# A change to a kernel

A Trainium2 kernel in raw Bass. Each change is traced through the code before it is run; then its result is given, and at the end why.

## The inputs

From the reference program:

~~~python
D_MODEL = 1024
BATCH = 1
SEQ = 256
DEPTH = 2
HEAD_DIM = 64
MOBA_HEADS = 8
MOBA_BLOCK = 256
MOBA_TOPK = 3
SB_HEADS = 8
MLA_HEADS = 8
MLA_Q_LORA = 256
MLA_KV_LORA = 128
MLA_NOPE = 64
MLA_ROPE = 32
MLA_V = 64
MLA_QK = MLA_NOPE + MLA_ROPE
ROPE_THETA = 500000.0
PARTIAL_ROT = HEAD_DIM // 4
Q_BLOCK = 128
D_FF = 2816
N_BRANCH = 3
BRANCH_W = 512
N_SUB = 3
EPS = 1e-6
MOBA_W = MOBA_HEADS * HEAD_DIM
SB_W = SB_HEADS * HEAD_DIM
SPLIT_1 = 3 * MOBA_W
SPLIT_2 = SPLIT_1 + 3 * SB_W
SPLIT_3 = SPLIT_2 + MLA_Q_LORA
SPLIT_4 = SPLIT_3 + MLA_KV_LORA
SPLIT_5 = SPLIT_4 + MLA_ROPE
N_IN = SPLIT_5 + N_BRANCH * D_MODEL
ROPE_THETA_2 = 10000.0
NORM_EPS = 1e-6
BIG = 1e9
NSA_HEADS = 8
NSA_KV_GROUPS = 2
NSA_HEADS_PER_GROUP = NSA_HEADS // NSA_KV_GROUPS
CMP_BLOCK = 32
CMP_STRIDE = 16
CMP_HIDDEN = 256
SLC_BLOCK = 64
SLC_TOPK = 16
WINDOW = 512
NSA_WIDTH = NSA_HEADS * HEAD_DIM
NSA_KV_WIDTH = NSA_KV_GROUPS * HEAD_DIM
DIFF_HEADS = 4
DIFF_QK_WIDTH = DIFF_HEADS * 2 * HEAD_DIM
def setup_inputs(seed=0):
    out = dict(first_inputs(seed))
    for name, value in second_inputs(seed + 1).items():
        if name != "x":
            out[name + "_2"] = value
    return out
def setup_inputs(seed=0):
    import zlib
    import numpy as np
    out = dict(_drawn_inputs(seed))
    spreads = {}
    factors = {'mla_q_norm': 4.281,
     'cmp_pos_k_2': 25.289,
     'cmp_k_w2_2': 2.675,
     'cmp_pos_v_2': 5.178,
     'diff_lq1_2': 4.712,
     'diff_lk1_2': 8.0,
     'diff_lq2_2': 3.483,
     'diff_lk2_2': 8.0,
     'diff_subln_2': 4.208,
     'sgu_norm_2': 8.0,
     'b_merge_2': 8.0,
     'sgu_b_2': 3.443,
     'ffn_norm_2': 2.92}
    for name, (base, spread) in spreads.items():
        noise = np.random.default_rng([zlib.crc32(name.encode()), seed]).standard_normal(out[name].shape)
        drawn = base * np.exp(spread * noise) if base else spread * noise
        out[name] = __import__('jax').numpy.asarray(drawn.astype(out[name].dtype))
    for name, factor in factors.items():
        out[name] = (out[name] * factor).astype(out[name].dtype)
    return out
~~~

## The kernel

This version passes the check below. Parts that the changes do not touch are left out, as marked.

~~~python
import math
from collections import Counter
from contextlib import ExitStack, contextmanager
import numpy as np
import concourse.bass as bass
from concourse import mybir
F32 = mybir.dt.float32
F32R = mybir.dt.float32r
I32 = mybir.dt.int32
ALU = mybir.AluOpType
ACT = mybir.ActivationFunctionType
AX = mybir.AxisListType
P = 128
S = 256
D = 1024
KD = D // P
DEPTH = 2
# ... lines 18 to 21 left out
TW = 2048
RING = 3
# ... lines 24 to 27 left out
C_CMP, N_CMP = 32, (S - 32) // 16 + 1
G = 2
# ... lines 30 to 35 left out
ADA_PER_SUB = 24
ADA_UNITS = DEPTH * 3 * ADA_PER_SUB
CONSTS = {}
# ... lines 39 to 43 left out
N_CONST = _at
N_MATRICES = CONSTS["invf"][0]
# ... lines 46 to 65 left out
N_LOADS = 2
# ... lines 67 to 98 left out
    "tile_used": 75, "ug_ready": 1, "vq_ready": 1, "vr_ready": 1, "vs_ready": 1, "vsum_ready": 1, "wt_ready":
# ... lines 100 to 106 left out
            "raw_full2": 2, "sil_ready": 2, "tile_used": 6}
# ... lines 108 to 111 left out
        self.eng, self.sems, self.n, self.loops = eng, sems, Counter(), []
# ... lines 113 to 118 left out
    def counts(self, name):
        self.n[name] += 1
        return self.sems[name], UNIT.get(name, 1)
    def next(self, name, k=1):
        self.n[name] += k
        return self.sems[name], self.value(name, self.n[name])
    def nth(self, name, n):
        assert n >= 1, (name, n)
        return self.sems[name], self.value(name, n)
    @contextmanager
    def layer(self, per):
        before = Counter(self.n)
# ... lines 131 to 136 left out
        before = Counter(self.n)
# ... lines 138 to 146 left out
def build(nc, w, ada, xin, cin, posin, const_in, block1_in, par1_in, block2_in, norms2_in, final_in, out):
    ctx = ExitStack()
    with ctx:
        def sb(name, shape, dt=F32):
            return ctx.enter_context(nc.sbuf_tensor(name, [P] + list(shape), dt))
        raw = sb("raw", [RING, TW])
        whi = sb("whi", [RING, TW], F32R)
# ... lines 154 to 156 left out
        hhi, hlo = hx[:, 0, :, :], hx[:, 1, :, :]
# ... lines 158 to 161 left out
        ff = sb("ff", [4, S])
        adat = sb("adat", [2, D])
        cact = sb("cact", [D])
        merged = sb("merged", [KD, S])
        set_a = sb("set_a", [20, S])
        set_b = sb("set_b", [12, S])
# ... lines 168 to 172 left out
        tables2 = sb("tables2", [2, S])
        const = sb("const", [N_CONST])
        blk = sb("blk", [max(N_BLOCK1, N_BLOCK2)])
# ... lines 176 to 178 left out
        x_sums = sb("x_sums", [2, 2])
        part = sb("part", [4])
        r_res = sb("r_res", [2])
        r_x = sb("r_x", [2])
        modc = sb("modc", [3, 24])
        modf = sb("modf", [3, 24])
# ... lines 185 to 193 left out
        gate_b = sb("gate_b", [24])
        idle = sb("idle", [384], F32R)
        spare = sb("spare", [1])
        ps = ctx.enter_context(nc.psum_tensor("ps", [P, 8, 512], F32))
        def c(name, rows=P):
            a, b = CONSTS[name]
            return const[0:rows, a:b]
# ... lines 201 to 206 left out
        def p1(layer, name, i=0, n=None):
            a, b = (layer * N_PAR1 + at for at in PAR1[name])
            return par1_all[:, a + i:a + i + n] if n else par1_all[:, a:b]
        sq = set_a[:, 0:8, :]
        res = set_a[:, 0:8, :].rearrange("p (t c) s -> p t (c s)", t=2)
        unit_x = set_a[:, 8:16, :].rearrange("p (t c) s -> p t (c s)", t=2)
        g_row = set_b[:, 4:8, :].rearrange("p c s -> p (c s)")
# ... lines 214 to 219 stand in the diff
        ident = c("ident")
        stat = ps[:, 6, :].rearrange("p (c s) -> p c s", c=2)
        names = ["raw_full0", "raw_full1", "raw_full2", "hi_ready", "lo_ready", "tile_used",
# ... lines 223 to 237 left out
        sems = {n: ctx.enter_context(nc.semaphore(n)) for n in names}
        s_load = ctx.enter_context(nc.semaphore("s_load"))
# ... lines 240 to 245 stand in the diff
        s_blk1 = ctx.enter_context(nc.semaphore("s_blk1"))
        s_blk2 = ctx.enter_context(nc.semaphore("s_blk2"))
        s_fnorm = ctx.enter_context(nc.semaphore("s_fnorm"))
        s_final = ctx.enter_context(nc.semaphore("s_final"))
        s_out = ctx.enter_context(nc.semaphore("s_out"))
# ... lines 251 to 271 left out
        pos_in = bufC[:, 0, 0:S].bitcast(I32)
# ... lines 273 to 304 left out
        early = adat[:, :, :].rearrange("p a (c s) -> p (a c) s", s=S)
        late = cact[:, :].rearrange("p (c s) -> p c s", s=S)
# ... lines 307 to 318 stand in the diff
                self.q, self.k, self.units, self.scale = q, k, units, scale
                self.turns, self.values, self.pair_units = turns, values, pair_units
# ... lines 321 to 333 left out
        diff = Instance(q_sb, k_sb, 8, HD ** -0.5, 4, lambda u, kb: vb[:, kb, 128 * u:128 * u + 128], 1,
                        lambda u: (0, 128), False, fused=True)
# ... lines 336 to 350 stand in the diff
                    .then_inc(sems[f"raw_full{j}"], 16)
            def load_ffn(first):
                with sp.Fori(0, NJ) as turn:
                    for j in range(RING):
                        sp.wait_ge(sems["lo_ready"], first + turn * RING + j + 1)
                        load(first + turn * RING + (RING + j), j)
            def load_mixer(first, tiles, beside):
                for k in range(tiles):
                    sp.wait_ge(sems["lo_ready"], first + k + 1)
                    load(first + (k + RING), k % RING)
                    beside(k)
            def exchange(dst, src, heads, half, ready):
                for head in heads:
                    for a, b in ((head, head + half), (head + half, head)):
                        sp.dma_start(dst[a:a + half], src[b:b + half]).then_inc(sems[ready], 16)
            def taken(n):
                sp.wait_ge(*T.nth("pj_out", T.n["pj_out"] + n))
# ... lines 368 to 406 left out
            at = DEPTH * B1_TILES + (DEPTH - 1) * B2_TILES
# ... lines 408 to 410 left out
                    sp.wait_ge(sems["lo_ready"], turn * RING + (at + MIX2_TILES + j + 1))
                    load(turn * RING + (at + MIX2_TILES + RING + j), j)
            for i in (0, 1, 3):
                t, at = i // 2, slice(i % 2 * 512, i % 2 * 512 + 512)
# ... lines 415 to 418 left out
        def _(pe):
# ... lines 420 to 422 left out
            fresh_h = [False]
            value_banks = [None, None]
            def blocks(out_ap, pairs, start=True, stop=True, skip=False):
                last = None
                for i, (sh, sl, mh, ml) in enumerate(pairs):
                    first, end = i == 0, i == len(pairs) - 1
# ... lines 429 to 455 left out
                last.then_inc(*T.counts("tile_used"))
# ... lines 457 to 490 left out
                chunk(bank, slot, 1).then_inc(*T.counts("tile_used"))
# ... lines 492 to 503 left out
            def values_lower():
# ... lines 505 to 508 left out
                last.then_inc(*T.counts("tile_used"))
            def values_upper():
                slot = tile()
                for t in range(2):
                    value_rows(slot, value_banks[t], t, 1).then_inc(*T.counts("tile_used" if t else "part_ready"))
            def project(kind):
# ... lines 515 to 518 left out
                bank = open_fill()
                last = features(bank, slot) if kind == "features" else tokens(bank, slot)
                last.then_inc(*T.counts("tile_used"))
# ... lines 522 to 534 stand in the diff
            def gate_row(i):
                pe.wait_ge(*T.next("gcol_ready"))
                for m in range(KD):
# ... lines 538 to 540 left out
            def wait_h(n):
                pe.wait_ge(*T.next("h_ready", n))
# ... lines 543 to 558 left out
            def turn(ins, u):
# ... lines 560 to 565 left out
                src = bufB[:, 0 if ins.fused else u % 2, :]
# ... lines 567 to 582 left out
            def weigh(ins, u, ready, before=lambda u: None):
# ... lines 584 to 586 left out
                units = (u, u + 1)
                o = [ps[a:b, 3, 0:S] for a, b in (ins.rows(i) for i in units)]
                first = ins.pair_units == 2 or u % 4 == 0
                for i in range(2):
                    emit = before(units[i])
                    if emit:
                        emit(o[i])
                        first = False
# ... lines 595 to 672 left out
                last.then_inc(*T.counts("tile_used"))
# ... lines 674 to 687 left out
                    rows(slot, 0, c_, 1).then_inc(*T.counts("tile_used"))
# ... lines 689 to 696 left out
                    rows(slot, 1, c_, 1).then_inc(*T.counts("tile_used"))
# ... lines 698 to 700 left out
            def wide(bank, slot, k, i, first):
                mm(ps[:, bank + i, :].rearrange("p (a s) -> p a s", a=2),
                   whi[:, slot, k * 256 + i * P:k * 256 + (i + 1) * P], hx[:, :, k, :], start=first, stop=False)
            def narrow(bank, slot, k, i, end):
                return mm(ps[:, bank + i, 0:S], wlo[:, slot, k * 256 + i * P:k * 256 + (i + 1) * P], hhi[:, k, :],
                          start=False, stop=end)
            def features_fresh(bank):
                slot = tile()
                for k in range(KD):
                    pe.wait_ge(*T.next("h_ready"))
# ... lines 711 to 715 left out
            def features_wide(bank):
                slot = T.n["lo_ready"] % RING
                pe.wait_ge(*T.nth("hi_ready", T.n["lo_ready"] + 1))
# ... lines 719 to 721 left out
                pe.wait_ge(*T.next("lo_ready"))
# ... lines 723 to 726 left out
            def gate_up():
                n = T.n["g_chunks"]
                T.n["g_chunks"] += 1
                for bank, summed in ((4, "ga_ready"), (6, "ua_ready")):
# ... lines 731 to 736 stand in the diff
                if gate is not None:
                    gate_row(gate)
                for c_, t in ((0, 0), (1, 0), (0, 1), (1, 1)):
                        last = blocks(ps[:, 2 * t + c_, :],
                                      [(yhi[:, parity, cc, t * P:(t + 1) * P], ylo[:, parity, cc, t * P:(t + 1) * P],
                                        whi[:, slot, cc * D + c_ * 512:cc * D + (c_ + 1) * 512],
                                        wlo[:, slot, cc * D + c_ * 512:cc * D + (c_ + 1) * 512]) for cc in range(2)],
                                      start=first, stop=end, skip=True)
# ... lines 745 to 752 stand in the diff
                    for parity in (1, 0):
                        gate_up()
                        down(parity)
                gate_up()
                down(1)
                down(0, end=True, gate=gate)
                if not more:
                    return
                keep_busy(28, 7)
                turn_rows()
# ... lines 763 to 775 stand in the diff
                    for i in range(4):
                        project("features")
# ... lines 778 to 792 left out
                    features(open_fill(), slot, width=128, chunks=1).then_inc(*T.counts("tile_used"))
# ... lines 794 to 804 left out
                                .then_inc(*T.counts("tile_used"))
# ... lines 806 to 827 left out
                                last.then_inc(*T.counts("tile_used" if i == 3 else "part_ready"))
# ... lines 829 to 845 left out
                                last.then_inc(*T.counts("tile_used" if t == 1 else "part_ready"))
# ... lines 847 to 888 left out
                        tokens(open_fill(), slot).then_inc(*T.counts("tile_used"))
                    slot = tile()
                    features(open_fill(), slot, width=128, chunks=1).then_inc(*T.counts("tile_used"))
# ... lines 892 to 909 left out
                            last.then_inc(*T.counts("tile_used"))
# ... lines 911 to 1027 left out
        def _(act):
            T = Tally(act, sems)
            A = nc.scalar.activation
            def split_high():
                k = T.n["hi_ready"]
                slot = k % RING
                act.wait_ge(*T.next(f"raw_full{slot}"))
                if k - (RING - 1) >= 1:
                    act.wait_ge(*T.nth("tile_used", k - (RING - 1)))
                A(whi[:, slot, :], raw[:, slot, :], ACT.Copy).then_inc(*T.counts("hi_ready"))
            def split_ahead():
                if T.n["hi_ready"] < T.n["tile_used"] + RING:
                    split_high()
            def tile_done(wait=True):
                split_ahead()
                if wait:
                    act.wait_ge(*T.next("tile_used"))
                else:
                    T.n["tile_used"] += 1
# ... lines 1047 to 1056 left out
                act.wait_ge(*T.nth("tile_used", T.n["tile_used"]))
# ... lines 1058 to 1073 left out
            def side(c_):
                return slice(512 * c_, 512 * c_ + 512)
            def add_square(src, t, c_, sums):
                return A(res[:, t, side(c_)], src, ACT.Square, accum_out=sums[:, t, c_:c_ + 1])
            def first_half(sums, t, col):
                act.drain()
                A(part[:, col:col + 1], sums[:, t, 0:1], ACT.Identity, bias=c("eps"), scale=1.0 / D)
            def row_root(sums, t, col, dst, ready, after=None):
                act.drain()
                if after:
                    act.wait_ge(*T.next(after))
                A(part[:, col:col + 1], sums[:, t, 1:2], ACT.Ln, bias=part[:, col:col + 1], scale=1.0 / D)
                act.drain()
                A(dst[:, t:t + 1], part[:, col:col + 1], ACT.Exp, scale=-0.5).then_inc(*ready)
# ... lines 1088 to 1096 left out
            def unit_rows(order, more=True):
# ... lines 1098 to 1105 left out
                A(unit_x[:, 1, side(0)], x[:, 1, side(0)], ACT.Copy, scale=r_x[:, 1:2]).then_inc(*T.counts("u1_ready"))
# ... lines 1107 to 1122 left out
            def sublayer_begin(gain, shift=None, new_gain=True):
                if new_gain:
                    act.wait_ge(*T.next("mods_ready"))
                for m in range(KD):
                    if m % 2 == 0:
                        act.wait_ge(*T.next("tr_ready"))
                    src = ps[:, H_BANK[m // 2], m % 2 * S:(m % 2 + 1) * S]
                    if shift is None:
                        A(hhi[:, m, :], src, ACT.Copy, scale=gain[:, m:m + 1]).then_inc(*T.counts("t2_ready"))
                        continue
# ... lines 1133 to 1138 stand in the diff
                A(dst, ps[:, 3, 0:S], ACT.Copy).then_inc(*T.counts("yhi_ready"))
            def exps(ins, u, t0):
                act.wait_ge(*T.next("sm_ready"))
                if u >= 2:
                    act.wait_ge(*T.nth("t_ready", t0 + (u // 2 if ins.fused else u - 1)))
                for i, (a, b) in enumerate(((0, 128), (128, 384))):
                    last = A(bufB[:, u % 2, a:b], bufA[:, u % 2, a:b], ACT.Exp, bias=nmax[:, u % 2, i:i + 1],
                             scale=-1.0, accum_out=esum[:, u % 2, i:i + 1])
                last.then_inc(*T.counts("e_ready"))
            def turned(ins, u, o0):
# ... lines 1149 to 1152 left out
                A(bufC[:, u % 2, :], ps[:, bank, 0:384], ACT.Copy).then_inc(*T.counts("pt_ready"))
# ... lines 1154 to 1199 left out
            def gate(i, columns, later):
# ... lines 1201 to 1205 left out
                for j in range(2):
                    last = A(gs[:, 2 * i + j, :], bank[:, j * S:(j + 1) * S], ACT.Identity if later else ACT.Tanh,
                             scale=0.5, bias=columns[:, j:j + 1])
                last.then_inc(*T.counts("pj_out"))
            def gate_into(dst, n, half, i, free):
# ... lines 1211 to 1214 left out
                for j in range(2):
                    last = A(dst[:, 2 * i + j, :], bank[:, j * S:(j + 1) * S], ACT.Tanh, scale=0.5,
                             bias=gate_b[:, c0 + j:c0 + j + 1])
# ... lines 1218 to 1244 left out
            def output_projection(plain):
                tile_done(False)
                tile_done(False)
                split_ahead()
                sublayer_end(plain, ACROSS, ("bank_done", "tile_used", "bank_done", "tile_used"), split_ahead)
# ... lines 1250 to 1256 stand in the diff
                        act.wait_ge(*T.nth("gu_free", T.n["sil_ready"]))
                    A(gate_sum, ps[:, 4:6, S:2 * S], ACT.Copy).then_inc(*T.counts("gb_ready"))
                    split_ahead()
                    act.wait_ge(*T.next("ga_ready"))
                    A(gate_sum, gate_sum, ACT.Silu).then_inc(*T.counts("sil_ready"))
                    act.wait_ge(*T.next("tile_used"))
                    A(up_sum, ps[:, 6:8, S:2 * S], ACT.Copy).then_inc(*T.counts("ub_ready"))
                gate_up()
                gate_up()
                tile_done(False)
                with T.loop((NJ - 3) // 2, FFN_BODY):
# ... lines 1268 to 1312 stand in the diff
                        take(set_a[:, 2 * i:2 * i + 2, :])
                    tile_done(False)
# ... lines 1315 to 1333 left out
                    A(cq_raw[:, 2, :], taken()[:, 0:S], ACT.Copy).then_inc(*T.counts("pj_out"))
# ... lines 1335 to 1532 left out
        def _(v):
# ... lines 1534 to 1542 left out
            def split_low():
                slot = T.n["lo_ready"] % RING
                v.wait_ge(*T.next("hi_ready"))
                tt(wlo[:, slot, :], raw[:, slot, :], whi[:, slot, :].bitcast(F32), ALU.subtract)\
                    .then_inc(*T.counts("lo_ready"))
            def tile_done(wait=True):
                if T.n["lo_ready"] < T.n["tile_used"] + RING:
                    split_low()
                if wait:
                    v.wait_ge(*T.next("tile_used"))
                else:
                    T.n["tile_used"] += 1
# ... lines 1555 to 1559 left out
            def shift_scale(layer, s):
                v.drain()
                tt(modf[:, s, 0:16], modc[:, s, 0:16], p1(layer, "ada_b", 24 * s, 16), ALU.add)
                v.drain()
                stt(out=modf[:, s, 8:16], in0=modf[:, s, 8:16], scalar=1.0, in1=p1(layer, "norm_pre", 8 * s, 8),
                    op0=ALU.add, op1=ALU.mult)
                v.drain()
            def gate_of(layer, s, weight):
                v.drain()
                tt(modf[:, s, 16:24], modc[:, s, 16:24], p1(layer, "ada_b", 24 * s + 16, 8), ALU.add)
                v.drain()
                stt(out=modf[:, s, 16:24], in0=modf[:, s, 16:24], scalar=1.0, in1=p1(layer, "norm_post", 8 * s, 8),
                    op0=ALU.add, op1=ALU.mult)
                if weight != 1.0:
                    v.drain()
                    ts(modf[:, s, 16:24], modf[:, s, 16:24], weight, None, ALU.mult)
                v.drain()
            def root():
                v.wait_ge(*T.next("rstd_ready"))
            def side(c_):
                return slice(512 * c_, 512 * c_ + 512)
# ... lines 1581 to 1640 left out
            def sublayer_begin(gain=None):
                for m in range(KD):
                    if gain is not None:
                        if m % 2 == 0:
                            v.wait_ge(*T.next("t2_ready", 2))
                        stt(out=hlo[:, m, :], in0=ps[:, H_BANK[m // 2], m % 2 * S:(m % 2 + 1) * S],
                            scalar=gain[:, m:m + 1], in1=hhi[:, m, :].bitcast(F32), op0=ALU.mult,
                            op1=ALU.subtract).then_inc(*T.counts("h_ready"))
                        continue
                    v.wait_ge(*T.next("t2_ready"))
                    if m < HI_BY_SCALAR:
                        nc.vector.tensor_copy(hhi[:, m, :], h32[:, m, :])
                        v.drain()
                    tt(hlo[:, m, :], h32[:, m, :], hhi[:, m, :].bitcast(F32), ALU.subtract)\
                        .then_inc(*T.counts("h_ready"))
                split_low()
            def new_gain():
                v.nop().then_inc(*T.counts("mods_ready"))
            def new_gate():
                v.nop().then_inc(*T.counts("gcol_ready"))
# ... lines 1661 to 1781 left out
            def output_projection(plain, after=lambda: None):
# ... lines 1783 to 1787 left out
                split_low()
                sublayer_end(plain, ACROSS, ("bank_done", "tile_used", "bank_done", "tile_used"))
# ... lines 1790 to 1796 stand in the diff
                    if own is not None:
                        ada_unit(modc[:, 2, own + i:own + i + 1])
                    elif ada_units == 3:
                        ada_unit(adac[:, i:i + 1])
                def ada(step, turn=None, count=ada_units):
                    def units():
# ... lines 1803 to 1805 left out
                        at = 16 + 3 * step if ada_units == 3 else 2 * (step - 2)
                        if turn is not None:
                            at = turn * (2 * ada_units) + at
                        nc.vector.tensor_copy(modulations[:, bass.ds(at, count)], adac[:, 0:count])
                        v.drain()
# ... lines 1811 to 1821 stand in the diff
                    tt(up_sum, up_sum, ps[:, 6:8, 0:S], ALU.add).then_inc(*T.counts("ua_ready"))
                    v.drain()
                    v.wait_ge(*T.next("sil_ready"))
                    tt(a32, gate_sum, up_sum, ALU.mult).then_inc(*T.counts("gu_free"))
                    v.drain()
                    parity = chunk[0] % 2
                    chunk[0] += 1
                    nc.vector.tensor_copy(yhi[:, parity, 0:2, :], a32)
                    v.drain()
# ... lines 1831 to 1842 stand in the diff
                extra = {3: ADA_BESIDE_1, 2: ADA_BESIDE_2, 0: {}}[ada_units]
                with T.loop((NJ - 3) // 2, {**FFN_BODY, **extra}) as turn:
                    for i in range(2):
# ... lines 1846 to 1850 left out
                last_tile_done(more)
                T.n["tile_used"] += 1
                ada(10, count=2)
# ... lines 1854 to 1867 stand in the diff
                r = tables2[:, i, :]
                stt(out=r, in0=kf, scalar=-PI2[0], in1=ang, op0=ALU.mult, op1=ALU.add)
# ... lines 1870 to 1874 left out
                if i == 0:
                    ts(r, r, math.pi / 2, None, ALU.add)
                else:
# ... lines 1878 to 1904 stand in the diff
                    def rope_moba(i):
                        x_ = set_a[:, 2 * i:2 * i + 2, :]
# ... lines 1907 to 1954 left out
                            if T.n["lo_ready"] < T.n["tile_used"] + RING:
# ... lines 1956 to 1976 left out
                    if layer == DEPTH - 1:
                        v.nop().then_inc(sems["block1_over"], 1)
# ... lines 1979 to 1993 left out
                    more = layer < DEPTH - 1
                    def last_gate():
                        gate_of(layer, 2, 0.5)
                        new_gate()
                        if more:
# ... lines 1999 to 2005 stand in the diff
                    sublayer_begin(norms2_all[:, 16 * layer:16 * layer + 8])
                    v.wait_ge(s_blk2, layer * 16 + 16)
                    ts(gate_b[:, 0:24], c2("b_merge"), 0.5, None, ALU.mult)
                    def rope_copy(i):
# ... lines 2010 to 2014 left out
                        tt(turned, turned, scaled, ALU.add).then_inc(*T.counts("rope_done"))
# ... lines 2016 to 2030 left out
                    for kind in range(2):
                        pos = c2("pos")[:, 16 * kind:16 * kind + 16]
                        for g in range(G):
                            for half in range(2):
                                src = x2[:, kind, g, 16 * half:16 * half + 240].rearrange("p (n c) -> p c n", c=16)
                                dst = xb32[kind].rearrange("p (c g n) -> p c g n", g=G, n=N_CMP)[:, 8 * half:8 * half + 8, g, :]
# ... lines 2037 to 2146 left out
                    tt(set_b[:, 0:4, :], set_b[:, 0:4, :], u_act, ALU.mult).then_inc(*T.counts("gh_pre"))
# ... lines 2148 to 2165 left out
        @block.gpsimd
        def _(g):
# ... lines 2168 to 2175 stand in the diff
            g.dma_start(tables[:, :, :], block1_in[:, N_BLOCK1:N_BLOCK1 + 4 * S]
                        .rearrange("p (a s) -> p a s", a=4)).then_inc(s_blk1, 16)
            g.dma_start(blk[:, 0:N_BLOCK1], block1_in[:, 0:N_BLOCK1]).then_inc(s_blk1, 16)
            with g.Fori(0, (ADA_UNITS - 16) // 2 - 1) as turn:
                for i in range(2):
                    g.wait_ge(sems["ada_used"], turn * 2 + i + 1)
                    g.dma_start(adat[:, i, :], ada[bass.ds(turn * 2 + (18 + i), 1), :, :]
                                .rearrange("a p n -> p (a n)")).then_inc(sems[f"ada_full{i}"], 16)
            g.wait_ge(sems["block1_over"], 1)
            for l in range(DEPTH):
                if l:
                    g.wait_ge(sems["mix_done"], l)
                g.dma_start(blk[:, 0:N_BLOCK2], block2_in[l]).then_inc(s_blk2, 16)
                g.wait_ge(s_blk2, 16 * (l + 1))
                wt = c2("sgu_wT").rearrange("p (g t) -> p g t", g=4)
                g.affine_select(out=wt, in_=wt, compare_op=ALU.is_ge, fill=0.0, base=0, pattern=[[0, 4], [1, P]],
                                channel_multiplier=-1).then_inc(sems["wt_ready"], 1)
            g.wait_ge(sems["mix_done"], DEPTH)
            g.dma_start(final_row, final_in.partition_broadcast(P)).then_inc(s_fnorm, 16)
PI2 = (6.28125, 2029.0 / 2 ** 20, 2 * math.pi - 6.28125 - 2029.0 / 2 ** 20)
ROUND = 1.5 * 2.0 ** 23
def constants():
# ... lines 2198 to 2220 left out
    def rotation(n_rot, size, start):
        h = n_rot // 2
        fr = np.power(f(500000.0), -np.arange(0, n_rot, 2, dtype=f) / f(n_rot)).astype(f)
        ang = (np.arange(S, dtype=f)[:, None] * fr[None, :]).astype(f)
# ... lines 2225 to 2250 left out
def weight_tiles(inp):
# ... lines 2252 to 2256 left out
    def ffn(wg, wu, wd):
        def down(j):
            put(slab(wd[256 * j:256 * j + 256], 0, D))
        for j in range(NJ):
            put(slab(wg, 256 * j))
            put(slab(wu, 256 * j))
            if j >= 1:
                down(j - 1)
        down(NJ - 1)
# ... lines 2266 to 2295 left out
        last = inp["mix_w_branch"][l, 2]
# ... lines 2297 to 2303 left out
    for l in range(DEPTH):
# ... lines 2305 to 2313 left out
        def gate(b, half, i):
# ... lines 2315 to 2349 left out
    const, block1 = constants()
    ada = inp["ada_w"].reshape(DEPTH, D, 3 * ADA_PER_SUB, P).transpose(0, 2, 3, 1).reshape(ADA_UNITS, P, D)
# ... lines 2352 to 2383 left out
~~~

## The check

Each version is built for the chip and then run in the instruction-level simulator with its race detector on. The run must end, and the outputs must be finite and agree with the reference within bounds. A version can fail by a data race, a semaphore race, a deadlock, NaN or inf, wrong values, a read of memory that it has not written, or a refusal by the build. The simulator fills memory that was never written with NaN and refuses most reads of bytes that still belong to an earlier tile.

## Change 1, to the kernel above

~~~diff
--- before.py
+++ after.py
@@ -214,6 +214,7 @@
         h32 = merged
         HI_BY_SCALAR = 5
         H_BANK = (6, 7, 0, 1)
+        FIRST_H_BANK = (0, 1, 2, 3)
         ACROSS = ((0, 0), (1, 0), (0, 1), (1, 1))
         ALONG = ((0, 0), (0, 1), (1, 0), (1, 1))
         final_row = adat[:, 0, :]
@@ -240,6 +241,7 @@
         s_x = ctx.enter_context(nc.semaphore("s_x"))
         s_first = [ctx.enter_context(nc.semaphore(f"s_first{i}")) for i in range(16)]
         s_c = ctx.enter_context(nc.semaphore("s_c"))
+        s_base = ctx.enter_context(nc.semaphore("s_base"))
         s_idle = ctx.enter_context(nc.semaphore("s_idle"))
         s_const = ctx.enter_context(nc.semaphore("s_const"))
         s_pos = ctx.enter_context(nc.semaphore("s_pos"))
@@ -307,12 +309,13 @@
         def gates_at(n, half):
             return early[:, 4 * half:4 * half + 4, :] if n == 1 else late if (n, half) == (2, 1) else gs
         cmpl = bufB[:, 0, 0:240]
-        first_ada = [raw[:, 1 + i // 2, (i % 2) * D:(i % 2 + 1) * D] for i in range(4)]
+        first_ada = [raw[:, i // 2, i % 2 * D:(i % 2 + 1) * D] for i in range(6)]
         first_ada += [t.rearrange("p a s -> p (a s)") for t in
-                      (set_b[:, 0:4, :], set_b[:, 4:8, :], set_b[:, 8:12, :], set_a[:, 16:20, :],
-                       merged[:, 0:4, :], merged[:, 4:8, :], ff[:, :, :])]
-        first_ada += [adat[:, 0, :], adat[:, 1, :]]
-        first_ada += [first_ada[2], first_ada[3], first_ada[4]]
+                      (set_b[:, 0:4, :], set_b[:, 4:8, :], set_b[:, 8:12, :], set_a[:, 0:4, :], set_a[:, 4:8, :],
+                       set_a[:, 16:20, :], ff[:, :, :])]
+        first_ada += [adat[:, 0, :], adat[:, 1, :], blk[:, 0:D]]
+        def first_unit(i):
+            return i // 2 + 8 * (i % 2)
         class Instance:
             def __init__(self, q, k, units, scale, turns, values, pair_units, rows, double_turn, fused=False,
                          halves=True):
@@ -336,15 +339,10 @@
         @block.sync
         def _(sp):
             sp.dma_start(cact[:, :], cin.partition_broadcast(P)).then_inc(s_c, 16)
-            sp.dma_start(raw[:, 0, :], w[0]).then_inc(sems["raw_full0"], 16)
-            for i in (2, 4, 6, 8, 10, 12):
-                sp.dma_start(first_ada[i], ada[i]).then_inc(s_first[i], 16)
-            for i in (13, 14, 15):
-                sp.wait_ge(sems["first_used"], i - 10)
-                sp.dma_start(first_ada[i], ada[i]).then_inc(s_first[i], 16)
-            for j, used in ((1, 2), (2, 15)):
-                sp.wait_ge(sems["first_used"], used)
-                sp.dma_start(raw[:, j, :], w[j]).then_inc(sems[f"raw_full{j}"], 16)
+            for i in range(0, 16, 2):
+                sp.dma_start(first_ada[i], ada[first_unit(i)]).then_inc(s_first[i], 16)
+            sp.wait_ge(sems["first_used"], 6)
+            sp.dma_start(raw[:, 2, :], w[2]).then_inc(sems["raw_full2"], 16)
             T = Tally(sp, sems)
             def load(at, j):
                 sp.dma_start(raw[:, j, :], w[bass.ds(at, 1), :, :].rearrange("a p n -> p (a n)"))\
@@ -522,13 +520,13 @@
             def keep_busy(n, bank):
                 for _ in range(n):
                     mm(ps[:, bank, 0:S], idle[:, 0:P], idle[:, P:P + S], start=True, stop=True)
-            def turn_rows():
+            def turn_rows(banks=H_BANK):
                 for t in range(2):
                     for c_ in range(2):
                         pe.wait_ge(*T.next("u1_ready" if (t, c_) == (1, 0) else "u_ready"))
                         for m in range(4 * c_, 4 * c_ + 4):
                             at = (m % 2) * S + t * P
-                            last = nc.tensor.transpose(ps[:, H_BANK[m // 2], at:at + P],
+                            last = nc.tensor.transpose(ps[:, banks[m // 2], at:at + P],
                                                        unit_x[:, t, m * P:(m + 1) * P], ident)
                             if t and m % 2:
                                 last.then_inc(*T.counts("tr_ready"))
@@ -731,6 +729,42 @@
                     if n >= 1:
                         pe.wait_ge(*T.nth(summed, n))
                     (features_fresh if fresh_h[0] else features_wide)(bank).then_inc(*T.counts("tile_used"))
+            def first_gate_up():
+                T.n["g_chunks"] += 1
+                fresh_h[0] = False
+                gate, up = (4, 0), (6, 1)
+                def wides(to, k):
+                    for i in range(2):
+                        wide(*to, k, i, k == 0)
+                def narrows(to, k):
+                    for i in range(2):
+                        last = narrow(*to, k, i, k == KD - 1)
+                    return last
+                pe.wait_ge(*T.nth("hi_ready", 1))
+                for k in range(4):
+                    pe.wait_ge(*T.next("h_ready"))
+                    wides(gate, k)
+                pe.wait_ge(*T.next("lo_ready"))
+                for k in range(4):
+                    narrows(gate, k)
+                pe.wait_ge(*T.nth("hi_ready", 2))
+                for k in range(4):
+                    wides(up, k)
+                pe.wait_ge(*T.next("lo_ready"))
+                for k in range(4):
+                    narrows(up, k)
+                for k in range(4, KD):
+                    pe.wait_ge(*T.next("h_ready"))
+                    wides(gate, k)
+                    last = narrows(gate, k)
+                    if k < 6:
+                        wides(up, k)
+                        narrows(up, k)
+                last.then_inc(*T.counts("tile_used"))
+                for k in range(6, KD):
+                    wides(up, k)
+                    last = narrows(up, k)
+                last.then_inc(*T.counts("tile_used"))
             def down(parity, first=False, end=False, gate=None):
                 slot = tile()
                 pe.wait_ge(*T.next("a_ready"))
@@ -745,8 +779,11 @@
                         if end and not (t and c_):
                             last.then_inc(*T.counts("bank_done"))
                 last.then_inc(*T.counts("tile_used"))
-            def ffn(gate=None, more=True):
-                gate_up()
+            def ffn(gate=None, more=True, first=False):
+                if first:
+                    first_gate_up()
+                else:
+                    gate_up()
                 gate_up()
                 down(0, first=True)
                 with T.loop((NJ - 3) // 2, FFN_BODY):
@@ -763,13 +800,12 @@
                 keep_busy(8, 2)
             pe.wait_ge(s_const, 16)
             pe.wait_ge(s_idle, 1)
-            turn_rows()
-            pe.wait_ge(sems["first_used"], 16)
-            keep_busy(8, 2)
+            turn_rows(FIRST_H_BANK)
+            keep_busy(20, 7)
             for layer in range(DEPTH):
                 with T.layer(LAYER1):
                     fresh_h[0] = True
-                    ffn(0)
+                    ffn(0, first=layer == 0)
                     fresh_h[0] = True
                     free6[0] = None
                     pe.wait_ge(s_blk1, 32)
@@ -1133,6 +1169,25 @@
                     for dst in (h32, hhi) if m >= HI_BY_SCALAR else (h32,):
                         last = A(dst[:, m, :], src, ACT.Identity, scale=gain[:, m:m + 1], bias=shift[:, m:m + 1])
                     last.then_inc(*T.counts("t2_ready"))
+            def first_pieces():
+                T.n["mods_ready"] += 1
+                act.wait_ge(s_base, 1)
+                for m in range(KD):
+                    if m == 4:
+                        act.wait_ge(sems["raw_full1"], 16)
+                        A(whi[:, 1, :], raw[:, 1, :], ACT.Copy).then_inc(sems["hi_ready"], 1)
+                    act.wait_ge(sems["first_used"], 2 * m + 2)
+                    A(modf[:, 0, m:m + 1], modc[:, 0, m:m + 1], ACT.Identity, bias=p1(0, "ada_b", m, 1))
+                    A(modf[:, 0, 8 + m:9 + m], modc[:, 0, 8 + m:9 + m], ACT.Identity,
+                      scale=p1(0, "norm_pre", m, 1), bias=gate_b[:, m:m + 1])
+                    act.drain()
+                    if m % 2 == 0:
+                        act.wait_ge(*T.next("tr_ready"))
+                    src = ps[:, FIRST_H_BANK[m // 2], m % 2 * S:(m % 2 + 1) * S]
+                    for dst in (h32, hhi):
+                        last = A(dst[:, m, :], src, ACT.Identity, scale=modf[:, 0, 8 + m:9 + m],
+                                 bias=modf[:, 0, m:m + 1])
+                    last.then_inc(*T.counts("t2_ready"))
             def pair_taken(dst, n_units):
                 T.n["o_ready"] += n_units
                 act.wait_ge(*T.nth("o_ready", T.n["o_ready"]))
@@ -1250,7 +1305,7 @@
             def last_tile_done(more):
                 if more:
                     split_ahead()
-            def ffn(plain, more=True):
+            def ffn(plain, more=True, sines=False):
                 def gate_up():
                     tile_done()
                     if T.n["sil_ready"] >= 1:
@@ -1268,45 +1323,49 @@
                     for _ in range(2):
                         gate_up()
                         tile_done(False)
+                if sines:
+                    act.wait_ge(sems["ang_ready"], 1)
+                    A(tables2[:, :, :], tables2[:, :, :], ACT.Sin).then_inc(sems["tab_ready"], 1)
                 gate_up()
                 use_ln_exp()
                 last_tile_done(more)
                 T.n["tile_used"] += 1
                 last_tile_done(more)
                 sublayer_end(plain, ALONG, ("bank_done", "bank_done", "bank_done", "tile_used"), more=more)
-            act.dma_start(pos_in, posin.partition_broadcast(P)).then_inc(s_pos, 16)
+            act.dma_start(first_ada[1], ada[first_unit(1)]).then_inc(s_first[1], 16)
+            act.dma_start(first_ada[3], ada[first_unit(3)]).then_inc(s_first[3], 16)
             act.dma_start(const[:, N_MATRICES:], const_in[:, N_MATRICES:]).then_inc(s_pos, 16)
             act.dma_start(const[:, 0:N_MATRICES], const_in[:, 0:N_MATRICES]).then_inc(s_const, 16)
-            for i in (0, 1, 3, 5, 7, 9, 11):
-                act.dma_start(first_ada[i], ada[i]).then_inc(s_first[i], 16)
-            act.wait_ge(s_pos, 32)
+            act.preload_act_table_set("silu_and_others")
             act.wait_ge(s_c, 16)
             A(cact[:, :], cact[:, :], ACT.Silu).then_inc(*T.counts("c_ready"))
-            act.wait_ge(*T.next("ang_ready"))
-            A(tables2[:, :, :], tables2[:, :, :], ACT.Sin).then_inc(*T.counts("tab_ready"))
+            for i in range(5, 16, 2):
+                act.dma_start(first_ada[i], ada[first_unit(i)]).then_inc(s_first[i], 16)
+            act.dma_start(pos_in, posin.partition_broadcast(P)).then_inc(s_pos, 16)
             use_ln_exp()
-            split_high()
+            act.wait_ge(s_pos, 16)
             act.wait_ge(s_x, 16)
-            for t, c_ in ((0, 0), (1, 0), (0, 1), (1, 1)):
-                add_square(x[:, t, side(c_)], t, c_, x_sums)
-                if c_ == 0:
-                    first_half(x_sums, t, 2 + t)
-                if (t, c_) == (0, 1):
-                    row_root(x_sums, 0, 2, r_x, T.counts("x_rms"))
-            row_root(x_sums, 1, 3, r_x, T.counts("x_rms"))
+            for t in range(2):
+                A(unit_x[:, t, :], x[:, t, :], ACT.Square, accum_out=x_sums[:, t, 0:1])
             act.drain()
+            A(r_x[:, :], x_sums[:, :, 0], ACT.Ln, bias=c("eps"), scale=1.0 / D)
+            act.drain()
+            A(r_x[:, :], r_x[:, :], ACT.Exp, scale=-0.5)
+            act.drain()
+            T.n["x_rms"] += 2
             for t, c_ in ALONG:
                 A(unit_x[:, t, side(c_)], x[:, t, side(c_)], ACT.Copy, scale=r_x[:, t:t + 1])\
                     .then_inc(*T.counts("u1_ready" if (t, c_) == (1, 0) else "u_ready"))
+            split_high()
             T.n["hi_ready"] += 1
             T.n["raw_full1"] += 1
             for layer in range(DEPTH):
                 with T.layer(LAYER1):
-                    sublayer_begin(modf[:, 0, 8:16], modf[:, 0, 0:8])
                     if layer == 0:
-                        act.wait_ge(sems["raw_full1"], 16)
-                        A(whi[:, 1, :], raw[:, 1, :], ACT.Copy).then_inc(sems["hi_ready"], 1)
-                    ffn(False)
+                        first_pieces()
+                    else:
+                        sublayer_begin(modf[:, 0, 8:16], modf[:, 0, 0:8])
+                    ffn(False, sines=layer == 0)
                     sublayer_begin(modf[:, 1, 8:16], modf[:, 1, 0:8])
                     for i in range(4):
                         tile_done()
@@ -1790,7 +1849,7 @@
             def last_tile_done(more):
                 if more:
                     split_low()
-            def ffn(ada_units=0, after=lambda: None, more=True, plain=False, own_gate=None):
+            def ffn(ada_units=0, after=lambda: None, more=True, plain=False, own_gate=None, beside=lambda i: None, fresh=False):
                 chunk = [0]
                 modulations = modc[:, :, :].rearrange("p a b -> p (a b)")
                 def unit(i, own):
@@ -1811,11 +1870,14 @@
                     if ada_units == 0 or (ada_units == 2 and turn is None):
                         return
                     units()
-                def gate_up(own=None):
+                def gate_up(own=None, fresh=False):
                     v.drain()
-                    tile_done(False)
+                    if not fresh:
+                        tile_done(False)
                     v.wait_ge(*T.next("gb_ready"))
                     tt(gate_sum, gate_sum, ps[:, 4:6, 0:S], ALU.add).then_inc(*T.counts("ga_ready"))
+                    if fresh:
+                        tile_done(False)
                     unit(0, own)
                     tile_done(False)
                     v.wait_ge(*T.next("ub_ready"))
@@ -1831,12 +1893,14 @@
                     tt(ylo[:, parity, 0:2, :], a32, yhi[:, parity, 0:2, :].bitcast(F32), ALU.subtract)\
                         .then_inc(*T.counts("a_ready"))
                     unit(1, own)
-                gate_up(own_gate)
+                gate_up(own_gate, fresh)
                 if own_gate is not None:
                     unit(2, own_gate)
                 ada(0)
+                beside(0)
                 gate_up(own_gate if own_gate is None else own_gate + 3)
                 tile_done(False)
+                beside(1)
                 if own_gate is not None:
                     unit(2, own_gate + 3)
                 ada(1)
@@ -1854,14 +1918,14 @@
                 if not plain:
                     take_gate()
                 sublayer_end(plain, ALONG, ("bank_done", "bank_done", "bank_done", "tile_used"), more)
-            v.wait_ge(s_pos, 32)
             posf, ang, kf = bufA[:, 0, 0:S], bufA[:, 1, 0:S], bufB[:, 0, 0:S]
-            nc.vector.tensor_copy(posf, pos_in[:, :])
-            v.drain()
-            ts(ang, posf, c("invf"), None, ALU.mult)
-            v.drain()
-            for i, quarter in enumerate((0.25, 0.0)):
-                ts(kf, ang, 1.0 / (2 * math.pi), quarter, ALU.mult, ALU.add)
+            def angles(i):
+                if i == 0:
+                    nc.vector.tensor_copy(posf, pos_in[:, :])
+                    v.drain()
+                    ts(ang, posf, c("invf"), None, ALU.mult)
+                    v.drain()
+                ts(kf, ang, 1.0 / (2 * math.pi), 0.0 if i else 0.25, ALU.mult, ALU.add)
                 v.drain()
                 ts(kf, kf, ROUND, ROUND, ALU.add, ALU.subtract)
                 v.drain()
@@ -1878,27 +1942,47 @@
                     ts(r, r, c("rsign"), None, ALU.mult)
                 v.drain()
                 last = ts(r, r, -3.1415925, 3.1415925, ALU.max, ALU.min)
-            last.then_inc(*T.counts("ang_ready"))
+                if i == 1:
+                    last.then_inc(sems["ang_ready"], 1)
             v.wait_ge(*T.next("c_ready"))
-            for i in range(16):
-                v.wait_ge(s_first[i], 16)
-                nc.vector.tensor_tensor_reduce(first_ada[i], first_ada[i], cact[:, :], 1.0, 0.0, ALU.mult, ALU.add,
-                                               modc[:, 0, i:i + 1]).then_inc(*T.counts("first_used"))
-                if i == 5:
-                    split_low()
+            def first(*units):
+                for i in units:
+                    u = first_unit(i)
+                    v.wait_ge(s_first[i], 16)
+                    nc.vector.tensor_tensor_reduce(first_ada[i], first_ada[i], cact[:, :], 1.0, 0.0, ALU.mult, ALU.add,
+                                                   modc[:, 0, u:u + 1]).then_inc(sems["first_used"], 1)
+            def first_low(*pieces):
+                for m in pieces:
+                    v.wait_ge(*T.next("t2_ready"))
+                    tt(hlo[:, m, :], h32[:, m, :], hhi[:, m, :].bitcast(F32), ALU.subtract)\
+                        .then_inc(*T.counts("h_ready"))
+            first(0, 1)
+            v.wait_ge(s_load, 16 * N_LOADS)
+            stt(out=gate_b[:, 0:8], in0=p1(0, "ada_b", 8, 8), scalar=1.0, in1=p1(0, "norm_pre", 0, 8),
+                op0=ALU.add, op1=ALU.mult).then_inc(s_base, 1)
+            first(2, 3, 4, 5, 6, 7, 8, 9)
+            split_low()
             T.n["x_rms"] += 2
             T.n["u_ready"] += 3
-            v.wait_ge(s_load, 16 * N_LOADS)
             cos1, sin1 = tables[:, 0, :], tables[:, 1, :]
             cosm, sinm = tables[64:96, 2, :], tables[64:96, 3, :]
             for layer in range(DEPTH):
                 with T.layer(LAYER1):
                     if layer == 0:
-                        shift_scale(0, 0)
                         new_gain()
-                    sublayer_begin()
+                        first_low(0)
+                        first(10, 11)
+                        first_low(1, 2, 3)
+                        first(12, 13)
+                        split_low()
+                        first_low(4, 5)
+                        first(14, 15)
+                        first_low(6, 7)
+                    else:
+                        sublayer_begin()
                     ts(gate_b[:, 0:24], p1(layer, "b_gate"), 0.5, None, ALU.mult)
-                    ffn(ada_units=3, after=lambda: (gate_of(layer, 0, 0.5), new_gate(), shift_scale(layer, 1), new_gain()))
+                    ffn(ada_units=3, after=lambda: (gate_of(layer, 0, 0.5), new_gate(), shift_scale(layer, 1), new_gain()),
+                        beside=angles if layer == 0 else lambda i: None, fresh=layer == 0)
                     sublayer_begin()
                     v.wait_ge(s_const, 16)
                     v.wait_ge(s_blk1, 32)
@@ -1999,7 +2083,7 @@
                             shift_scale(layer + 1, 0)
                             v.nop().then_inc(sems["mods_ready"], 1)
                     ffn(ada_units=2 if more else 0, after=last_gate, own_gate=18)
-            v.wait_ge(*T.next("tab_ready"))
+            v.wait_ge(sems["tab_ready"], 1)
             cos2, sin2 = tables2[:, 0, :], tables2[:, 1, :]
             for layer in range(DEPTH):
                 with T.layer(LAYER2):
@@ -2168,8 +2252,14 @@
             g.memset(idle[:, :].bitcast(F32), 1.0).then_inc(s_idle, 1)
             g.dma_start(par1_all[:, :], par1_in).then_inc(s_load, 16)
             g.dma_start(norms2_all[:, :], norms2_in[:, 0:16 * DEPTH]).then_inc(s_load, 16)
-            g.wait_ge(s_first[3], 16)
+            g.wait_ge(s_first[1], 16)
             g.dma_start(x[:, :, :], xin).then_inc(s_x, 16)
+            g.wait_ge(s_first[5], 16)
+            g.wait_ge(sems["first_used"], 2)
+            g.dma_start(raw[:, 0, :], w[0]).then_inc(sems["raw_full0"], 16)
+            g.wait_ge(s_first[9], 16)
+            g.wait_ge(sems["first_used"], 4)
+            g.dma_start(raw[:, 1, :], w[1]).then_inc(sems["raw_full1"], 16)
             g.wait_ge(sems["first_used"], 16)
             for i in range(2):
                 g.dma_start(adat[:, i, :], ada[16 + i]).then_inc(sems[f"ada_full{i}"], 16)
~~~

### Trace

1. Hunks, in order.
- `FIRST_H_BANK = (0, 1, 2, 3)` is added, and so is a new semaphore `s_base`.
- `first_ada` is re-mapped: raw slots 0 to 2 hold i=0..5, `set_b` 6..8, `set_a[0:8]` 9..10, `set_a[16:20]` 11, `ff` 12, `adat` 13..14, `blk[:, 0:D]` 15. `first_unit` gives the column.
- Sync loads even i, then raw slot 2.
- PE: `turn_rows` takes banks, `first_gate_up` uses banks 4..7, `keep_busy(20, 7)` replaces bank 2.
- ACT: `first_pieces`; `sines` inside the FFN; a new prologue for DMAs, `s_pos`, Square, Ln and Exp; `x_rms` is only tallied.
- Vector: `angles` moves beside the FFN; `first`, `first_low`, `s_base`; the `s_pos` wait is removed; `tab_ready` is waited directly.
- GpSimd: x waits on `s_first[1]`; raw slots 0 and 1 are loaded here.

2. Modulation index. `first_unit`: i=0→0, 1→8, 2→1, 3→9, 14→7, 15→15. Piece m needs columns m and 8+m, which are i=2m and 2m+1. ACT waits `first_used >= 2 * m + 2`: 2 for m=0, 10 for m=4, 16 for m=7. This is exact, because Vector issues i in order.

3. Arithmetic. Before: gain = (modc + ada_b + 1)·norm_pre. Now `gate_b` = (ada_b+1)·norm_pre and the ACT computes modc·norm_pre + `gate_b`. The two are equal. Parameters reach ACT through Vector's `s_load` wait and then `s_base`. `gate_b` is overwritten only after `first_low(6, 7)`, which needs the eighth `t2_ready`, so that closes.

4. Raw slots. Slot 0 holds i=0,1, refilled after `first_used` 2. Slot 1 holds i=2,3, refilled after 4. Slot 2 holds i=4,5, refilled after 6. Each wait covers both readers. `unit_x` is `set_a[8:16]`, disjoint from i=9,10,11; the new Square writes there instead of into `res`. `blk` is reloaded by GpSimd after `first_used` 16. Whether `blk` has 1024 columns depends on a left-out constant.

5. Could the interleaving lock? `first(0..9)` needs only loads; `split_low` needs `hi_ready` 1, given by ACT after x and raw slot 0 (`first_used` 2). ACT m=0..3 needs at most 8. At m=4 ACT waits `raw_full1` (needs `first_used` 4), raises `hi_ready` to 2, then needs 10. m=5 needs 12: `first(10, 11)` follows `first_low(0)`. m=6 needs 14: `first(12, 13)` follows pieces 1..3. m=7 needs 16: `first(14, 15)` follows pieces 4,5. No cycle.

6. PE. `turn_rows` writes banks 0..3, and the gate and up sums go to 4..7. `keep_busy` on bank 7 ends before `wides(up, 0)` with start set, on the same engine in order. Gate: k=0..3 wide, then narrow, then 4..7; the stop falls at k=7. Up: k=0..3, then 4,5, then 6,7. `h_ready` is waited 8 times. `tile_used` rises twice, after the gate's k=7 and the up's k=7. ACT's `tile_done` raises `hi_ready` 3 before it waits, and Vector's moved `tile_done(False)` can then split slot 2. This closes.

7. The ACT prologue's semaphore. Two DMAs increment `s_pos` by 16: `act.dma_start(const[:, N_MATRICES:], ...).then_inc(s_pos, 16)` and, later, `act.dma_start(pos_in, ...).then_inc(s_pos, 16)`. Both are issued before `act.wait_ge(s_pos, 16)`. Which increments meet the wait? The total is 32, the wait asks for 16, and nothing between the two DMAs waits for the first. The Trainium skill's DMA page says engines finish independently, that an intermediate value does not show which bytes have landed, and that two DMAs in flight sharing one semaphore can pass such a wait early. Being first on the ACT queue does not give completion order. The `s_c` wait between them is for another DMA. So the wait can be met by a mix, or by `pos_in` alone.

8. What depends on it? `A(r_x[:, :], x_sums[:, :, 0], ACT.Ln, bias=c("eps"), ...)` reads const columns. `c("eps")` is used from the part under `s_pos` if it lies past `N_MATRICES`; its offset is left out, but before this `Ln` that DMA is otherwise covered by nothing printed. The old code waited for 32 on both ACT and Vector, which covered both transfers.

9. Vector's side. `v.wait_ge(s_pos, 32)` is removed, and `angles(0)` runs `nc.vector.tensor_copy(posf, pos_in[:, :])` and reads `c("invf")`, which is at `N_MATRICES` exactly. Vector's only path to the `pos_in` DMA is through ACT's 16-wait, which does not order it. Its `s_const` wait comes later and names the other half. So `pos_in` has no complete ordering with its reader either: a data race behind the same fault. In time the load would normally have landed long before.

10. `x_rms`. Before, ACT's `row_root(..., T.counts("x_rms"))` raised the semaphore twice, and Vector skipped those with `T.n["x_rms"] += 2`. Now ACT's Exp has no `then_inc`, only `T.n["x_rms"] += 2`, while Vector still adds 2. If a left-out Vector wait uses `T.next("x_rms")`, it asks for 3 where the first end of a sublayer supplies 1 and 2, which would stall. The waiting lines are left out, so this stays possible and not shown. It would come after the FFN.

11. `ang_ready` and `tab_ready`. Vector increments once at i=1, ACT waits 1 before Sin, and Vector waits `tab_ready` 1 before LAYER2. Both angle passes come before the FFN's last chunk, so no cycle is printed here.

12. Ranking. The earliest fault is the 16-wait on `s_pos` with two 16-increment DMAs outstanding on every schedule. It is visible to a detector at the ACT prologue, before `pos_in` is read by Vector and before any `x_rms` stall. Index maps, slot reuse and matmul order hold. The forecast is a semaphore race, with a data race on `pos_in` or const as the nearest alternative and a deadlock on `x_rms` behind it.

Verdict before the run: it fails with a semaphore race (chance of passing: 7 in 100).

### Result

The version failed with a semaphore race.

~~~text
SemaphoreRace: Activation (I-12769) waits for semaphore $222 s_pos >= 16, which can be met by Activation (I-12755) (incremented it to 16) and also by Activation (I-12766) (incremented it to 32): on hardware the wait may pass after either.
~~~

## Trying a fix

Step 7 found the race: I-12755 is the const[:, N_MATRICES:] transfer (to 16), I-12766 the pos_in transfer (to 32), and I-12769 the wait for 16. A wait for 32 covers both transfers and the Vector reads downstream. Step 10's two missing x_rms increments are likely needed too, and are restored.

~~~diff
--- before.py
+++ after.py
@@ -1344,5 +1344,5 @@
             act.dma_start(pos_in, posin.partition_broadcast(P)).then_inc(s_pos, 16)
             use_ln_exp()
-            act.wait_ge(s_pos, 16)
+            act.wait_ge(s_pos, 32)
             act.wait_ge(s_x, 16)
             for t in range(2):
@@ -1351,7 +1351,7 @@
             A(r_x[:, :], x_sums[:, :, 0], ACT.Ln, bias=c("eps"), scale=1.0 / D)
             act.drain()
-            A(r_x[:, :], r_x[:, :], ACT.Exp, scale=-0.5)
+            for t in range(2):
+                A(r_x[:, t:t + 1], r_x[:, t:t + 1], ACT.Exp, scale=-0.5).then_inc(*T.counts("x_rms"))
             act.drain()
-            T.n["x_rms"] += 2
             for t, c_ in ALONG:
                 A(unit_x[:, t, side(c_)], x[:, t, side(c_)], ACT.Copy, scale=r_x[:, t:t + 1])\
~~~

Only two increments of 16 reach s_pos, so a wait for 32 needs both, and Vector reads pos_in and invf only after t2_ready, which follows that wait. No transfer depends on ACT passing it, so it adds no cycle. The semaphore x_rms again stands at 2, as both tallies assume. The size of blk, the reuse of buffers beside the FFN and left-out waits remain as risks that the first fault may have hidden. Chance of passing: 66 in 100.

The patched version stopped with an error in the simulator.

~~~text
RuntimeError: Attempt to update semaphore #100 raw_full0 but it's being used by a software dma
~~~

### A second try, on top of the first

The run no longer reports s_pos; another fault that it hid now shows, and the first patch did not touch it. The message names semaphore #100 raw_full0, in use by a software DMA when something else updates it. The change moved the fills of slots 0 and 1 to GpSimd: g.dma_start(raw[:, 0, :], w[0]) adds 16 to raw_full0, and the w[1] line does the same to raw_full1. A DMA from GpSimd is a software one. The refills in load(at, j) come from Sync, a hardware path, and add to the same raw_full semaphores. Before the change all of these came from Sync. The repair must give each raw_full semaphore one kind of DMA. Sync already fills slot 2, so it takes slots 0 and 1 too, after first_used 2 and 4. The GpSimd waits on s_first[5] and s_first[9] only held back those two fills, and go with them.

~~~diff
--- before.py
+++ after.py
@@ -342,6 +342,7 @@
             for i in range(0, 16, 2):
                 sp.dma_start(first_ada[i], ada[first_unit(i)]).then_inc(s_first[i], 16)
-            sp.wait_ge(sems["first_used"], 6)
-            sp.dma_start(raw[:, 2, :], w[2]).then_inc(sems["raw_full2"], 16)
+            for j in range(RING):
+                sp.wait_ge(sems["first_used"], 2 * j + 2)
+                sp.dma_start(raw[:, j, :], w[j]).then_inc(sems[f"raw_full{j}"], 16)
             T = Tally(sp, sems)
             def load(at, j):
@@ -2255,10 +2256,4 @@
             g.wait_ge(s_first[1], 16)
             g.dma_start(x[:, :, :], xin).then_inc(s_x, 16)
-            g.wait_ge(s_first[5], 16)
-            g.wait_ge(sems["first_used"], 2)
-            g.dma_start(raw[:, 0, :], w[0]).then_inc(sems["raw_full0"], 16)
-            g.wait_ge(s_first[9], 16)
-            g.wait_ge(sems["first_used"], 4)
-            g.dma_start(raw[:, 1, :], w[1]).then_inc(sems["raw_full1"], 16)
             g.wait_ge(sems["first_used"], 16)
             for i in range(2):
~~~

All printed increments of the three raw_full semaphores now come from Sync. Each fill still follows the two reductions that read its slot, and Sync has issued every even s_first load before its first wait, while ACT issues the odd ones, so no cycle arises. The counts stay the same. The rest of the new start has not been seen to run to the end, so a later race or a left-out wait may still show. Chance of passing: 70 in 100.

The patched version passed the check.

The run confirms that the patched version has neither message and passes; it was not run on a chip. The patch cures both faults, with more order than needed: ACT's `Ln` reads no `pos_in` yet waits for it. It gives up that overlap and the fills of slots 0 and 1 from GpSimd. Restoring `x_rms` was a guess at left-out waits; no run tested that hunk alone. The first try says that no transfer depends on ACT passing the wait. That holds for the two on `s_pos`, but Sync's refills in `load` wait for `lo_ready`, which follows ACT's `hi_ready`; the waited transfers do not depend on them, so no cycle arises. A semaphore of its own for `pos_in`, with Vector waiting on it before `angles(0)` reads, would also separate the two transfers.

## Why change 1 failed

The deciding rule is in the Trainium skill's DMA page: two DMAs in flight on one semaphore can fill each other's count, and issue order does not give completion order. Before the change, ACT and Vector each waited for the full total.

A chip could therefore run the angles on positions that have not landed, and also the `Ln` on an `eps` that has not, if that column lies past `N_MATRICES`. This was not run on a chip.

The second fault has its own rule, which the simulator enforces: a semaphore in use by a software DMA may not be updated by something else. The same page says that DMAs issued from GpSimd have software-generated descriptors and those from Sync hardware-generated ones. Before the change, Sync issued every printed fill of the ring, so the two kinds did not meet.

The trace in hindsight. The forecast was right, and by the right cause. Step 7 decided it, and step 9 rightly added that Vector had lost its own wait on `pos_in`. The patched version leaves Vector without one and orders it through ACT's longer wait, `u_ready`, PE and `t2_ready`.

The trace missed the second fault. Step 1 noted that GpSimd loads raw slots 0 and 1, and step 4 checked when those slots may be refilled. Neither asked which kind of DMA raises `raw_full0` there and which raises it in `load`.

Step 5 says that `first(0..9)` needs only loads. Vector also waits for `c_ready` first, which ACT raises after its `Silu`; that needs only the `s_c` load, so the step's finding of no cycle stands.

Step 8 rested on the left-out offset of `c("eps")`, which stays unproven. Step 4 left the width of `blk` open; the patched version passes with that mapping unchanged, so nothing the check tests goes wrong there. Step 10 left the `x_rms` stall possible. The patched version restores the increments, so whether their absence would have stalled is not settled.

To carry over. When a change lowers or removes a wait on a semaphore that several DMAs increment, compare the waited value with the sum of all increments that may have arrived or be in flight when the wait is met. If it is less than that sum, an increment left uncounted is safe only when it is ordered after the wait, or after the increments that the wait counts. Otherwise the wait does not identify which transfer has landed, even when all were issued from one queue. When a DMA moves to another engine, list everything else that updates its semaphore, and keep software and hardware DMAs on separate semaphores.
